# A change to a kernel

A Trainium2 kernel in raw Bass. Each change is traced through the code before it is run; then its result is given, and at the end why.

## The inputs

From the reference program:

~~~python
D_MODEL = 1024
BATCH = 1
SEQ = 1024
DEPTH = 1
PLE_DIM = 256
MIX_WIDTH = D_MODEL
POOL_WIDTH = MIX_WIDTH // 2
POOL_WINDOWS = (2, 4, 8, 16)
N_POOL_GROUPS = len(POOL_WINDOWS)
POOL_GROUP = POOL_WIDTH // N_POOL_GROUPS
HEAD_DIM = 64
ATTN_WIDTH = MIX_WIDTH - POOL_WIDTH
N_Q_HEADS = ATTN_WIDTH // HEAD_DIM
N_KV_HEADS = 2
GQA_GROUP = N_Q_HEADS // N_KV_HEADS
KV_WIDTH = N_KV_HEADS * HEAD_DIM
IN_WIDTH = POOL_WIDTH + ATTN_WIDTH + 2 * KV_WIDTH
WINDOW = 128
BLOCK = 128
D_FF = 4 * D_MODEL
LN_EPS = 1e-5
DEEPNORM_ALPHA = (2 * DEPTH) ** 0.25
DEEPNORM_BETA = (8 * DEPTH) ** -0.25
NEG_INF = -1e30
CHUNK = 64
N_PREV_CHUNKS = 8
BAND = (N_PREV_CHUNKS + 1) * CHUNK
H_A = 8
H_B = 8
W_A = H_A * HEAD_DIM
W_B = H_B * HEAD_DIM
W_MIX = W_A + W_B
W_IN = 3 * W_MIX
REL_CLIP = 128
SB_BLOCK = 128
D_FF_2 = 2816
CONV_WIDTH = 3
N_MOD = 6
EPS = 1e-6
_drawn_inputs = setup_inputs
def setup_inputs(seed=0):
    out = dict(first_inputs(seed))
    for name, value in second_inputs(seed + 1).items():
        if name != "x":
            out[name + "_2"] = value
    return out
def setup_inputs(seed=0):
    import zlib
    import numpy as np
    out = dict(_drawn_inputs(seed))
    spreads = {}
    factors = {'attn_sinks': 8.0, 'ln1_b': 2.676, 'b_ple_gate': 8.0, 'conv_b_2': 5.569}
    for name, (base, spread) in spreads.items():
        noise = np.random.default_rng([zlib.crc32(name.encode()), seed]).standard_normal(out[name].shape)
        drawn = base * np.exp(spread * noise) if base else spread * noise
        out[name] = __import__('jax').numpy.asarray(drawn.astype(out[name].dtype))
    for name, factor in factors.items():
        out[name] = (out[name] * factor).astype(out[name].dtype)
    return out
~~~

## The kernel

This version passes the check below. Parts that the changes do not touch are left out, as marked.

~~~python
import concourse.bass as bass
from concourse import mybir
from contextlib import ExitStack
F32 = mybir.dt.float32
F32R = mybir.dt.float32r
I32 = mybir.dt.int32
ALU = mybir.AluOpType
ACT = mybir.ActivationFunctionType
ds = bass.ds
P = 128
D = 1024
S = 1024
KT = D // P
RT = S // P
HB = 512
# ... lines 16 to 18 left out
QSCALE = 0.125
# ... lines 20 to 23 left out
BIG = 1e30
# ... lines 25 to 42 left out
        rows, at = [], list(loads)
# ... lines 44 to 58 left out
SEG = stream_table()
class Chain:
    def __init__(self, eng, sem):
        self.eng, self.sem, self.base, self.n, self.at = eng, sem, 0, 0, None
    def enter(self, i, per, first=0):
        self.base += self.n - first * per
        self.at, self.per, self.n = i, per, 0
    def leave(self, times):
        assert self.n == self.per, (self.n, self.per)
        self.base, self.at, self.n = self.base + times * self.per, None, 0
    def link(self, ins):
        ins.then_inc(self.sem, 1)
        self.n += 1
        if self.at is None:
            self.eng.wait_ge(self.sem, self.base + self.n)
        else:
            self.eng.wait_ge(self.sem, self.at * self.per + (self.base + self.n))
def build(nc, x, p, w_in, w_pool, pool_scale, attn_sinks, w_out, ln1_g, ln1_b, w_ff1, w_ff2,
# ... lines 77 to 83 left out
    with ctx:
        ctx.enter_context(nc.allow_non_contiguous_dma("per-feature vectors go to partitions"))
        def sem(name):
            return ctx.enter_context(nc.semaphore(name))
# ... lines 88 to 92 left out
        def place(name, shape, dt, at):
            return nc.alloc_sbuf_tensor_at(name, shape, dt, offset=at)
        KB = 1024
        R_T = region(64 * KB)
        R_A = region(32 * KB)
        R_H = region(32 * KB)
        R_M = region(32 * KB)
        R_S = region(20 * KB)
        R_W = region(10 * KB)
        R_B = region(26 * KB + 64)
        def small(name, shape, dt=F32):
            n = 4
            for s_ in shape[1:]:
                n *= s_
            return place(name, shape, dt, region((n + 31) // 32 * 32))
# ... lines 108 to 112 left out
        hid_hi = place("hid_hi", [P, 4, S], F32R, R_H)
        hid_lo = place("hid_lo", [P, 4, S], F32R, R_H + 16 * KB)
        rows2 = place("rows2", [P, RT, D], F32, R_H)
        rows3 = place("rows3", [P, RT, D], F32, R_M)
        p_rows = place("p_rows", [P, RT, 256], F32, R_H + 8 * KB)
        mv_hi = place("mv_hi", [P, 4, D], F32R, R_M)
        mv_lo = place("mv_lo", [P, 4, D], F32R, R_M + 16 * KB)
        def qkv_set(name, q_at, kv_at):
            return dict(
# ... lines 122 to 130 stand in the diff
        mw_hi = place("mw_hi", [P, 4, D], F32R, R_H)
        mw_lo = place("mw_lo", [P, 4, D], F32R, R_H + 16 * KB)
        st_hi = place("st_hi", [P, 2, 10, P], F32R, R_S)
        st_lo = place("st_lo", [P, 2, 10, P], F32R, R_S + 10 * KB)
        raw = place("raw", [P, 2, 10 * P], F32, R_W)
        evac = place("evac", [P, 2, S], F32, R_B)
        turned_f = place("turned_f", [P, 4, HB], F32, R_B)
        row_a = place("row_a", [P, D], F32, R_B + 8 * KB)
        row_b = place("row_b", [P, D], F32, R_B + 12 * KB)
# ... lines 140 to 147 left out
        wq_lo = place("wq_lo", [P, KT, P], F32R, R_H + 12 * KB)
        mod_T = place("mod_T", [P, 4, HB], F32, R_H + 16 * KB)
        sq_sum = place("sq_sum", [P, S], F32, R_H + 24 * KB)
        rdiag = place("rdiag", [P, RT, P], F32, R_H + 28 * KB)
        AW = 6 * D // 8
        ada_raw = place("ada_raw", [P, 2, AW], F32, R_B + 16 * KB)
        ada_acc = place("ada_acc", [P, AW], F32, R_B + 22 * KB)
        gated1 = place("gated1", [P, D], F32, R_B + 16 * KB)
        gated2 = place("gated2", [P, D], F32, R_B + 8 * KB)
# ... lines 157 to 163 stand in the diff
        pT1_hi = place("pT1_hi", [P, RT * 2 * P], F32R, R_B + 8 * KB)
        pT1_lo = place("pT1_lo", [P, RT * 2 * P], F32R, R_B + 16 * KB)
        logit1 = place("logit1", [P, 3, 2 * P + 4], F32, R_H)
        prob1 = place("prob1", [P, RING, 2 * P + 4], F32, R_H + 3200)
        NA = WA * P
        prob2 = place("prob2", [P, 2, NA], F32, R_B)
        pT2_hi = place("pT2_hi", [P, 2, NA], F32R, R_B + 5 * KB)
        pT2_lo = place("pT2_lo", [P, 2, NA], F32R, R_B + 10 * KB)
        bias2 = [place(f"bias2{b}", [P, 2, NA], F32, R_B + (15 + 5 * b) * KB) for b in range(2)]
# ... lines 173 to 197 left out
        c_act = small("c_act", [P, 8])
        pscale = small("pscale", [P, 4])
        b_gate = small("b_gate", [P, 8])
        gab = small("gab", [P, 8])
        cw = small("cw", [P, 3, 44])
        cb = small("cb", [P, 44])
        rsq_a = small("rsq_a", [P, 8])
        rsq_b = small("rsq_b", [P, 8])
        rsq_m = small("rsq_m", [P, 8])
# ... lines 207 to 212 stand in the diff
        std = small("std", [P, 2])
        rstd = small("rstd", [P, 1])
        nmr = small("nmr", [P, 1])
        ssq = small("ssq", [P, 16])
        rms = small("rms", [P, 16])
        rinv = small("rinv", [P, 16])
        mx = small("mx", [P, 16])
        nmx = small("nmx", [P, 16])
        den = small("den", [P, 16])
# ... lines 222 to 226 left out
        pd = ctx.enter_context(nc.psum_tensor("pd", [P, 2, 2 * HB], F32))
# ... lines 228 to 238 left out
        t_free = sem("t_free")
        x_used = sem("x_used")
# ... lines 241 to 248 left out
        jb_done = sem("jb_done")
        jb_hi = sem("jb_hi")
        jb_lo = sem("jb_lo")
# ... lines 252 to 255 left out
        x_back = [sem(f"x_back{r}") for r in range(RT)]
        base_consts = sem("base_consts")
        consts = sem("consts")
        gsetup = sem("gsetup")
# ... lines 260 to 267 left out
        s_done = sem("s_done")
        nm_ready = sem("nm_ready")
        p_ready = sem("p_ready")
# ... lines 271 to 379 left out
        NJ1, NJ2, NL2 = len(JOBS1), len(JOBS2), 6
# ... lines 381 to 407 left out
            return [job[:4] for job in stick_jobs(s) if job[4] == KT - 1]
        PLAN1 = job_plan(JOBS1, 0, 14, 16)
        N1 = 64
        PLAN_A = pair_plan()
        N2 = 64
        ALONE = [("V", 0), ("Q", 0), ("V", 1), ("Q", 1), ("K", 0), ("K", 1), ("T", 0), ("T", 1)]
# ... lines 414 to 422 stand in the diff
            if n > 4:
                return pd[:, :, :].rearrange("p a b -> p (a b)")[:, HB + hh * 896:HB + hh * 896 + n * P]
            return pd[:, 1, hh * HB:hh * HB + n * P]
        def ended(part):
            return [(e, kind, half) for e, kind, half, k in part if k == KT - 1]
        def unit_of(name, i, c):
            seg = SEG[name]
            u, slot, load, t = seg["rows"][c]
            def val(per, base):
# ... lines 432 to 462 left out
        def _(sp):
# ... lines 464 to 549 left out
            def in2_load(name, base, i, c):
                _, slot, _, _ = SEG[name]["rows"][c]
# ... lines 552 to 578 left out
            def up_load(name, i, c, base, t, m):
                _, slot, _, _ = SEG[name]["rows"][c]
# ... lines 581 to 611 left out
        def _(pool):
            def split(name, i, c):
                seg = SEG[name]
                u, slot, load, t = seg["rows"][c]
                g, size = UN[name] + c, 8 * P
                at = 0 if i is None else i
                def val(per, base):
                    return base if i is None else at * per + base
                pool.wait_ge(raw_in[slot], val(seg["per"][slot], load))
                if u == "M":
                    m = sum(r_[0] == "M" for r_ in seg["rows"][:c])
                    j, ch = m % 4, CH[name] + m // 4
                    if name == "out" and m == 0:
                        pool.wait_ge(s_done, 48)
                    if name == "out" and m >= 4:
                        if m == 4:
                            pool.wait_ge(pv_done, 64)
                        hi, lo = mw_hi[:, j, :], mw_lo[:, j, :]
                    else:
                        if j == 0 and ch > 0:
                            pool.wait_ge(m_rows, val(8, 8 * ch))
                        hi, lo = mv_hi[:, j, :], mv_lo[:, j, :]
                else:
                    T = TILE[name] + t
                    if name == "in2a" and (i, c) == (0, 2):
                        pool.wait_ge(tile_done, TILE["in2a"])
                        pool.wait_ge(ple_done, KT)
                    elif name in ("in2a", "in2b"):
                        w = T - TILE["in2a"] - 2
                        pool.wait_ge(jb_done, val(2 * NJ2, 4 * NJ1 + NJ2 * (w // 3) + 2 * (w % 3) + 2))
                    elif name == "in" and T >= 8:
                        pool.wait_ge(jb_done, NJ1 * (T - 7))
                    elif i is not None or T >= 2:
                        pool.wait_ge(tile_done, val(seg["tiles"], T - 1))
                    at_slot = (T + 1) % 2 if name in ("in2a", "in2b") else T % 2
                    hi = st_hi[:, at_slot, 0:size // P, :].rearrange("p k n -> p (k n)")
                    lo = st_lo[:, at_slot, 0:size // P, :].rearrange("p k n -> p (k n)")
                src = raw[:, slot, 0:size]
                nk = size // P
                pool.tensor_tensor(hi.rearrange("p (k n) -> p k n", n=P), src.rearrange("p (k n) -> p k n", n=P),
                                   ones[:, :].unsqueeze(1).to_broadcast([P, nk, P]), ALU.mult).then_inc(split_hi, 1)
                pool.wait_ge(split_hi, val(seg["units"], g + 1))
                pool.tensor_tensor(lo, src, hi.bitcast(F32), ALU.subtract).then_inc(w_ready, 1)
            g_n = [0]
            def then(ins):
                g_n[0] += 1
                ins.then_inc(gsetup, 1)
            then(pool.memset(ident[:, :], 0.0))
            then(pool.memset(ones[:, :], 1.0))
            then(pool.memset(drop[:, :], 0.0))
            then(pool.memset(eps[:, 0:1], LN_EPS))
            then(pool.memset(eps[:, 1:2], RMS_EPS))
# ... lines 664 to 670 stand in the diff
                                    base=0, pattern=[[-1, P]], channel_multiplier=1))
            pool.wait_ge(gsetup, g_n[0])
            pool.sem_inc(base_consts, 1)
# ... lines 674 to 688 stand in the diff
            for c in range(2):
                split("ffa", None, c)
            pool.wait_ge(w_ready, UN["in2a"] + 2)
            def add_squares(side, totals, sem_, landed, pairs=range(4)):
                for n in range(4 * pairs[0], 4 * pairs[-1] + 4):
                    pair, half, part = n // 4, n % 4 // 2, n % 2
                    f, total = out_features(side, pair, half)[:, part * 2 * P:(part + 1) * 2 * P], totals[n % 4]
                    pool.wait_ge(landed, 4 * pair + 2 * half + 2)
                    if n < 4:
                        pool.tensor_tensor(total[:, :], f, f, ALU.mult).then_inc(sem_, 1)
                    else:
                        pool.wait_ge(sem_, max(2 * n - 4, 4))
                        pool.tensor_tensor(sq_pair[:, :], f, f, ALU.mult).then_inc(sem_, 1)
# ... lines 702 to 710 left out
        def _(pe):
            pe.wait_ge(base_consts, 1)
            def passes(out_ap, a_hi, a_lo, b_hi, b_lo, start, stop, check=False):
                pe.matmul(out_ap, a_hi, b_hi, start=start, stop=False, skip_group_check=check)
                pe.matmul(out_ap, a_hi, b_lo, start=False, stop=False, skip_group_check=check)
                return pe.matmul(out_ap, a_lo, b_hi, start=False, stop=stop, skip_group_check=check)
# ... lines 717 to 828 left out
            def v_rows(t):
                pe.wait_ge(t_free, t + 1)
# ... lines 831 to 838 left out
            def jobs1(j, part):
                for e, _, half, k in part:
                    if k == 0:
                        if half == 0:
                            pe.wait_ge(w_ready, 7 + j)
                        if j:
                            pe.wait_ge(jb_lo, NJ1 * j + e - 1)
                    last = product(half, j % 2, half, k)
                    if k == KT - 1:
                        last.then_inc(jb_done, 1)
            def jobs2(i, q, part):
                for e, kind, half, k in part:
                    if k == 0 or kind == "T":
                        if kind != "T" and half == 0:
                            pe.wait_ge(w_ready, i * 6 + (UN["in2a"] + 3 * q + e // 2 + 1))
                        if q < 5:
                            if e in (1, 2):
                                pe.wait_ge(jb_hi, i * (2 * NJ2) + (4 * NJ1 + NJ2 * q + e))
                            else:
                                pe.wait_ge(jb_lo, i * (2 * NL2) + (4 * NJ1 + NL2 * q + max(e - 2, 0)))
                        elif (q, e) == (5, 0):
                            pe.wait_ge(jb_lo, i * (2 * NL2) + (4 * NJ1 + NL2 * q))
                        elif e in (2, 3):
                            pe.wait_ge(jb_hi, i * (2 * NJ2) + (4 * NJ1 + NJ2 * q + e - 1))
                        elif e < 2:
                            pe.wait_ge(jb_lo, i * (2 * NL2) + (4 * NJ1 + NL2 * q + e - 1))
                        else:
                            pe.wait_ge(jb_lo, i * (2 * NL2) + (4 * NJ1 + NL2 * q + e - 3))
# ... lines 867 to 873 left out
                    if k == KT - 1:
                        last.then_inc(jb_done, 1)
            def jobs3(s):
                for q, e, kind, half, k in stick_jobs(s):
                    hi, lo, bank = 4 * NJ1 + NJ2 * q, 4 * NJ1 + NL2 * q, BANK3[e]
                    if kind == "T":
                        pe.wait_ge(jb_hi, hi + e)
# ... lines 881 to 883 left out
                    else:
                        if k == 0:
# ... lines 886 to 888 left out
                            pe.wait_ge(jb_lo, lo + done)
                        last = product(bank, (3 * q + "QKV".index(kind) + 1) % 2, half, k)
                    if k == KT - 1:
                        last.then_inc(jb_done, 1)
# ... lines 893 to 898 left out
                    pool_mix(t - 1)
            v_rows(5)
            pe.wait_ge(t_free, 6)
            for part in PLAN1[1]:
                jobs1(0, part)
            def nothing(s=0):
# ... lines 905 to 919 stand in the diff
                if g >= 2:
                    pe.wait_ge(pt_lo_s, g - 1)
                for j in range(n):
                    last = pe.transpose(pt[:, 2 + g % 2, j * P:(j + 1) * P],
# ... lines 924 to 930 stand in the diff
                              pT1_hi[:, col:col + n * P], pT1_lo[:, col:col + n * P], first, False, True)
            def outputs1(g):
                j, hh, qt, _ = step1(g)
                f = g // 8
                if g == 0:
                    pe.wait_ge(x_used, 6)
# ... lines 937 to 944 left out
                    last = values1(hh, kt, 4, 1, kt * 2 * P + P, True)
                else:
                    last = values1(hh, kt, kt, 2, kt * 2 * P, kt == 0)
                if qt == 7:
                    last = values1(hh, 7, 7, 1, 7 * 2 * P, False)
# ... lines 950 to 956 stand in the diff
                if g + 2 < N1:
                    scores1(g + 2)
                if g >= 5:
                    outputs1(g - 5)
                if g < 48:
                    jobs1(g // 16 + 1, PLAN1[1][g % 16])
# ... lines 963 to 1013 left out
            def ff_chunk(i, last=False):
                for j in (2, 3):
                    chunk_tile("ff", i, j, 4, 4, T_FF, 8 * CH["ff"] if j < 3 else None)
                if not last:
                    chunk_tile("ff", i, 4, 4, 4, T_FF)
                    pe.wait_ge(x_used, i * 4 + (T_FF + 4))
                    pe.wait_ge(w_ready, i * 8 + (UN["ff"] + 4))
                    for r in range(RT):
                        if r < 2:
                            pe.wait_ge(t_free, i * 4 + (T_FF + 4 + r))
# ... lines 1024 to 1026 left out
                else:
                    def waits(r):
                        pe.wait_ge(t_free, i * 4 + (T_FF + 4 - r))
                        pe.wait_ge(m_free, i * 8 + (8 * CH["ff"] + r - 1))
                        if r:
                            pe.wait_ge(x_used, i * 4 + (T_FF + 3))
                            pe.wait_ge(w_ready, UN["ffb"] + 4)
                    early_rows(i, CH["ff"], "ffb", 4, waits, lambda: pe.wait_ge(x_used, i * 4 + (T_FF + 4)))
# ... lines 1035 to 1134 left out
            def scores2(z0):
                pair, _, qt, n = step2(z0)
# ... lines 1137 to 1142 left out
                def term(hh, m, c0, c1):
                    b, k0 = slice(64 * hh, 64 * hh + 64), (qt - n + 1) * P
# ... lines 1145 to 1211 left out
            def scores3(z0):
                pair, _, qt, c, nt, kt0 = stick_step(z0)
# ... lines 1214 to 1218 left out
                k0 = kt0 * P
# ... lines 1220 to 1227 left out
                if c == 0:
                    for hh in range(2):
                        pe.matmul(o[hh][:, (nt - 1) * P:nt * P], ident_r[:, :], drop_r[:, :], start=False, stop=True,
                                  skip_group_check=True).then_inc(b_s, 1)
# ... lines 1232 to 1240 left out
            def outputs3(z):
# ... lines 1242 to 1251 left out
                for j in range(nt):
# ... lines 1253 to 1256 left out
                    last = pe.matmul(o, v_lo, w_hi, start=False, stop=j == nt - 1 and c == qt // 4,
                                     skip_group_check=True)
# ... lines 1259 to 1317 left out
            def up_chunk(i, name, nh, first, last=False):
# ... lines 1319 to 1323 left out
                if not last:
                    pe.wait_ge(x_used, at * per + ready)
                    pe.wait_ge(w_ready, at * SEG[name]["units"] + (UN[name] + nh))
                    for r in range(RT):
                        if r < 2:
                            pe.wait_ge(t_free, at * per + (ready + r))
                        row(r, at, CH[name], hid_hi, hid_lo, 0, nh, (mv_hi, mv_lo))
                else:
                    def waits(r):
                        pe.wait_ge(t_free, ready - r)
                        pe.wait_ge(m_free, 8 * CH[name] + r - 1)
                        if r:
                            pe.wait_ge(x_used, ready - 2)
                            pe.wait_ge(w_ready, UN[name] + nh)
                    early_rows(0, CH[name], name, nh, waits, lambda: pe.wait_ge(x_used, ready))
# ... lines 1339 to 1346 left out
        def _(act):
# ... lines 1348 to 1355 left out
            def tp_plain(name, n, hi_of):
                for b in n:
                    job = TPJ[name] + b
                    act.wait_ge(tp_done, job + 1)
                    act.activation(hi_of(b), pt[:, job % 4, :], ACT.Copy).then_inc(tp_hi, 1)
            def tp_scaled(name, scale_of, bias_of):
                for b in range(16):
# ... lines 1363 to 1367 left out
                    bias = bias_of(kt) if bias_of else 0.0
                    act.activation(evac[:, 0, (b % 2) * HB:(b % 2 + 1) * HB], pt[:, job % 4, :], ACT.Identity,
                                   bias=bias, scale=scale_of(kt)).then_inc(tp_hi, 1)
# ... lines 1371 to 1375 left out
            def tile_out(i, per, t, buf, func=ACT.Copy, **kw):
                act.wait_ge(tile_done, i * per + (t + 1))
                if not isinstance(i, int) or t + per * i >= 2:
                    act.wait_ge(x_used, i * per + (t - 1))
                act.activation(buf[:, t % 2, :], pd[:, t % 2, :], func, **kw).then_inc(t_free, 1)
            tp_plain("x", range(16), to_actT(8))
            act.wait_ge(vecs, 16 * 4)
            act.activation(c_act[:, :], c_col[:, :], ACT.Sigmoid).then_inc(c_ready, 1)
            for t in range(5):
                tile_out(0, 0, t, evac_att)
                if t:
                    act.wait_ge(pool_mm, t)
# ... lines 1388 to 1393 stand in the diff
                    act.wait_ge(*landed)
                    if u == 17:
                        act.wait_ge(w_ready, UN["in2a"] + 17)
                    act.activation(hi, src, ACT.Copy).then_inc(split_hi, 1)
            def job_hi(i, n, kv, ends, q, q_slot=0, one=False):
                for e, kind, half in ends:
                    act.wait_ge(jb_done, i * (2 * NJ2) + (n + e + 1))
                    bank = 0 if one else BANK3[e] if q is not None and q != "alone" and q >= 5 else half
                    src = pd[:, q_slot if kind == "Q" else 0, bank * HB:(bank + 1) * HB]
                    cols = slice(half * HB, (half + 1) * HB)
                    if kind == "V":
                        act.activation(v_cols[:, cols], src, ACT.Copy).then_inc(jb_hi, 1)
                    elif kind == "T":
                        act.activation(kv["v"][:, 4 * half:4 * half + 4, 0, :, :],
                                       src.rearrange("p (r h c) -> p r h c", h=2, c=64), ACT.Copy).then_inc(jb_hi, 1)
                    elif kind == "Q":
                        act.activation(kv["q"][0][:, cols], src, ACT.Copy, scale=QSCALE).then_inc(jb_hi, 1)
                    else:
                        act.activation(kv["k"][0][:, cols], src, ACT.Copy).then_inc(jb_hi, 1)
            def value_hi(j):
                act.wait_ge(o_evac, 4 * j + 4)
# ... lines 1415 to 1421 stand in the diff
                    act.activation(actT_hi[:, s // 2, :], ypool[:, s // 2, :], ACT.Copy).then_inc(yp_hi, 1)
            def exps1(g):
                n, s = step1(g)[3] * P, g % 16
                act.wait_ge(nm_ready, g + 1)
# ... lines 1426 to 1432 stand in the diff
                act.activation(prob1[:, g % RING, 0:n], prob1[:, g % RING, 0:n], ACT.Copy,
                               scale=rinv[:, s:s + 1]).then_inc(scaled, 1)
            def parts1(g):
                qt, n = step1(g)[2:]
                f = g // 8
                act.wait_ge(pt_done, g + 1)
                if f:
                    act.wait_ge(ov_done, 7 * (f - 1) + min(qt + 1, 7))
                c0 = (2 * qt + 1 - n) * P
                act.activation(pT1_hi[:, c0:c0 + n * P], pt[:, 2 + g % 2, 0:n * P], ACT.Copy)\
                    .then_inc(pt_hi_s, 1)
            def evac1(f, half):
                j, hh = f // 2, f % 2
                b = slice(64 * hh, 64 * hh + 64)
# ... lines 1447 to 1453 stand in the diff
                if 49 <= g <= N1:
                    scale1(g - 1)
                if 3 <= g < N1 + 3:
                    parts1(g - 3)
                    beside1((g - 3) // 16, (g - 3) % 16)
# ... lines 1459 to 1464 left out
            act.sem_inc(t_free, 4)
# ... lines 1466 to 1469 left out
            def std_of(n):
                act.wait_ge(stat_in, n + 1)
                act.activation(std[:, n % 2:n % 2 + 1], mv2[:, n % 2, 1:2], ACT.Sqrt, bias=eps[:, 0:1]).then_inc(std_done, 1)
            def turned_rows(name, bs, cols):
                for b in bs:
# ... lines 1475 to 1481 left out
                    if b % 2:
                        act.activation(actT_hi[:, kt, b // 8 * HB:(b // 8 + 1) * HB], pt[:, job % 4, :], ACT.Identity,
                                       bias=bk, scale=gk).then_inc(tp_odd, 1)
            def norm_rows(name, base, cols):
                for r in range(RT):
                    std_of(base + r)
                    act.wait_ge(shift_rdy, base + r + 1)
                    act.activation(acc[:, r, :], acc[:, r, :], ACT.Identity, bias=nmx[:, r:r + 1],
                                   scale=rinv[:, r:r + 1]).then_inc(row_done, 1)
# ... lines 1491 to 1493 left out
            def weight_hi(name, i, c):
                hi, _, src, free, landed, _ = unit_of(name, i, c)
# ... lines 1496 to 1498 left out
                act.activation(hi, src, ACT.Copy).then_inc(split_hi, 1)
# ... lines 1500 to 1530 left out
            def gate_sig(c):
# ... lines 1532 to 1534 left out
                act.activation(gate_s[:, c % 2, :], pd[:, c % 2, :], ACT.Sigmoid, bias=b_gate[:, c:c + 1])\
                    .then_inc(t_free, 1)
# ... lines 1537 to 1588 left out
            def last_root(half):
                act.wait_ge(sq_rows, half + 1)
                act.activation(rms[:, 4 * half:4 * half + 4], pd[:, 0, half * HB:half * HB + 4], ACT.Sqrt,
                               bias=eps[:, 1:2], scale=1.0 / D).then_inc(rms_rows, 1)
# ... lines 1593 to 1622 left out
            def exps2(z):
                s, n = col2(z), step2(z)[3] * P
                act.wait_ge(nm_ready, N1 + z + 1)
                act.activation(prob2[:, z % 2, 0:n], prob2[:, z % 2, 0:n], ACT.Exp, bias=nmx[:, s:s + 1],
                               accum_out=den[:, s:s + 1]).then_inc(p_ready, 1)
# ... lines 1628 to 1633 left out
            for z in range(N2 + 2):
                if 2 <= z < N2 + 2:
                    parts2(z - 2)
                if 1 <= z <= N2:
                    q, part = 1 + (z - 1) // 16, ended(PLAN_A[(z - 1) % 16])
# ... lines 1639 to 1669 left out
            def mix_weight_hi(c):
                hi, _, src, free, landed, _ = unit_of("out2", None, c)
# ... lines 1672 to 1675 left out
            def beside3(s):
                if 2 <= s < 10:
                    if s > 2:
                        act.wait_ge(oa_sq, s - 2)
                    act.activation(oa_junk[:, :], rows2[:, s - 2, 0:HB], ACT.Square,
                                   accum_out=ssq[:, s - 2:s - 1]).then_inc(oa_sq, 1)
# ... lines 1682 to 1758 left out
            act.wait_ge(x_used, T_UP + 44)
            act.dma_start(row_g[:, :], spread(final_g_2, 0, D)).then_inc(g_in, 16)
            for r in range(RT):
                act.wait_ge(row_done, 16 + r + 1)
                act.activation(sq_junk[:, :], acc[:, r, :], ACT.Square,
                               accum_out=ssq[:, r:r + 1]).then_inc(sq_done, 1)
# ... lines 1765 to 1768 left out
        def _(dve):
            ch = Chain(dve, vchain)
            link = ch.link
            def split(hi, lo, src, sem_):
                link(dve.tensor_copy(hi, src))
                dve.tensor_tensor(lo, src, hi.bitcast(F32), ALU.subtract).then_inc(sem_, 1)
# ... lines 1775 to 1791 left out
            dve.tensor_tensor(c_act[:, :], c_act[:, :], c_col[:, :], ALU.mult).then_inc(ada_used, 2)
            for g in range(4):
                dve.wait_ge(t_free, g + 1)
# ... lines 1795 to 1803 left out
                link(dve.tensor_tensor(src[:, 0:w], src[:, 0:w], wcount[:, 0:w], ALU.mult))
                link(dve.tensor_tensor(src[:, 0:w], src[:, 0:w], u[:, 0:w], ALU.subtract))
                link(dve.scalar_tensor_tensor(out=src[:, w:S], in0=src[:, w:S], scalar=1.0 / w, in1=u[:, w:S],
                                              op0=ALU.mult, op1=ALU.subtract))
                dve.sem_inc(x_used, 1)
                if g:
# ... lines 1810 to 1819 stand in the diff
                    dve.wait_ge(split_hi, n)
                    dve.tensor_tensor(lo, src, hi.bitcast(F32), ALU.subtract).then_inc(w_ready, 1)
            def job_lo(i, n, kv, ends, q, q_slot=0, one=False):
                for e, kind, half in ends:
                    if kind == "V":
                        continue
                    dve.wait_ge(jb_hi, i * (2 * NJ2) + (n + e + 1))
                    bank = 0 if one else BANK3[e] if q is not None and q != "alone" and q >= 5 else half
                    src = pd[:, q_slot if kind == "Q" else 0, bank * HB:(bank + 1) * HB]
                    cols = slice(half * HB, (half + 1) * HB)
                    if kind == "Q":
                        hi, lo = kv["q"]
                        dve.scalar_tensor_tensor(out=lo[:, cols], in0=src, scalar=QSCALE, in1=hi[:, cols].bitcast(F32),
                                                 op0=ALU.mult, op1=ALU.subtract).then_inc(jb_lo, 1)
                    elif kind == "K":
                        hi, lo = kv["k"]
                        dve.tensor_tensor(lo[:, cols], src, hi[:, cols].bitcast(F32), ALU.subtract).then_inc(jb_lo, 1)
                    else:
                        v = kv["v"][:, 4 * half:4 * half + 4, :, :, :]
                        dve.tensor_tensor(v[:, :, 1, :, :], src.rearrange("p (r h c) -> p r h c", h=2, c=64),
                                          v[:, :, 0, :, :].bitcast(F32), ALU.subtract).then_inc(jb_lo, 1)
            def value_lo(j):
                dve.wait_ge(oc_hi, j + 1)
                dve.tensor_tensor(actT_lo[:, 4 + j, :], o1T[:, j, :], actT_hi[:, 4 + j, :].bitcast(F32),
# ... lines 1844 to 1850 stand in the diff
                    dve.tensor_tensor(actT_lo[:, g, :], ypool[:, g, :], actT_hi[:, g, :].bitcast(F32),
                                      ALU.subtract).then_inc(yp_lo, 1)
            def top1(g):
                j, hh, qt, n = step1(g)
                s = g % 16
                dve.wait_ge(s_done, g + 1)
                if g >= 3:
                    dve.wait_ge(p_ready, g - 2)
# ... lines 1859 to 1868 stand in the diff
                dve.wait_ge(p_ready, g + 1)
                if g >= 48:
                    dve.reciprocal(rinv[:, s:s + 1], den[:, s:s + 1]).then_inc(rinv1_rdy, 1)
                    return
                link(dve.reciprocal(rinv[:, s:s + 1], den[:, s:s + 1]))
                dve.tensor_scalar(prob1[:, g % RING, 0:n], prob1[:, g % RING, 0:n], rinv[:, s:s + 1], None,
                                  ALU.mult).then_inc(scaled, 1)
            def low1(g):
                qt, n = step1(g)[2:]
                dve.wait_ge(pt_hi_s, g + 1)
                c0 = (2 * qt + 1 - n) * P
# ... lines 1880 to 1888 stand in the diff
                if 1 <= g <= N1:
                    scale1(g - 1)
                if g >= 4:
                    low1(g - 4)
                    beside1((g - 4) // 16, (g - 4) % 16)
            for j in range(4):
                value_lo(j)
            dve.sem_inc(x_used, 4)
# ... lines 1897 to 1902 left out
            def shift(r, n):
                dve.wait_ge(std_done, n)
                link(dve.reciprocal(rinv[:, r:r + 1], std[:, r % 2:r % 2 + 1]))
                dve.scalar_tensor_tensor(out=nmx[:, r:r + 1], in0=mv2[:, r % 2, 0:1], scalar=-1.0,
                                         in1=rinv[:, r:r + 1], op0=ALU.mult, op1=ALU.mult).then_inc(shift_rdy, 1)
            odd = [0]
            def turned_lo(name, bs):
                for b in bs:
                    job, kt = TPJ[name] + b, b % 8
                    c = slice(b // 8 * HB, (b // 8 + 1) * HB)
                    if b % 2:
                        odd[0] += 1
                        dve.wait_ge(tp_odd, odd[0])
                        dve.tensor_tensor(actT_lo[:, kt, c], turned_f[:, b % 4, :], actT_hi[:, kt, c].bitcast(F32),
                                          ALU.subtract).then_inc(tp_lo, 1)
# ... lines 1918 to 1951 left out
            def weight_lo(name, i, c):
                hi, lo, src, _, _, n = unit_of(name, i, c)
                dve.wait_ge(split_hi, n)
                dve.tensor_tensor(lo, src, hi.bitcast(F32), ALU.subtract).then_inc(w_ready, 1)
            def ada_step(i, k):
                dve.wait_ge(ada_in[k % 2], i * 64 + 16 * (k // 2 + 1))
                if k == 0:
                    ins = dve.tensor_scalar(ada_acc[:, :], ada_raw[:, 0, :], c_act[:, 0:1], None, ALU.mult)
                else:
                    dve.wait_ge(ada_used, i * 8 + (k + 2))
                    ins = dve.scalar_tensor_tensor(out=ada_acc[:, :], in0=ada_raw[:, k % 2, :],
                                                   scalar=c_act[:, k:k + 1], in1=ada_acc[:, :],
                                                   op0=ALU.mult, op1=ALU.add)
                ins.then_inc(ada_used, 1)
# ... lines 1966 to 2090 left out
            def top2(z):
                pair, hh, _, n = step2(z)
# ... lines 2093 to 2098 left out
                link(dve.tensor_tensor_reduce(out=prob2[:, z % 2, 0:n], in0=x,
                                              in1=bias2[pair % 2][:, hh, NA - n:NA], scale=1.0,
                                              scalar=-3e38, op0=ALU.add, op1=ALU.max,
                                              accum_out=mx[:, s:s + 1]))
# ... lines 2103 to 2126 left out
            for z in range(N2 + 4):
# ... lines 2128 to 2131 left out
                if 1 <= z <= N2:
                    q, part = 1 + (z - 1) // 16, ended(PLAN_A[(z - 1) % 16])
# ... lines 2134 to 2172 left out
            def mix_weight_lo(c):
                hi, lo, src, _, _, n = unit_of("out2", None, c)
# ... lines 2175 to 2271 left out
            def up_tiles(i, name, nh, first, f0, last=False):
                at = 0 if i is None else i
                per = 0 if i is None else 8
                for j in range(nh):
                    dve.wait_ge(x_used, at * per + (first + 2 * j))
                    for v in range(2):
# ... lines 2278 to 2285 left out
                        ins = dve.scalar_tensor_tensor(out=y[:, 2:S], in0=u[:, 0:S - 2], scalar=cw[:, 0, ds(f, 1)],
# ... lines 2287 to 2336 left out
def kernel(**inputs):
# ... lines 2338 to 2343 left out
    for name in _INS:
# ... lines 2345 to 2349 left out
        args.append(nc.dram_tensor(f"in_{name}", a.shape, _mybir.dt.from_np(a.dtype), kind="ExternalInput").ap())
    args.append(nc.dram_tensor("out_0", (1, S, D), F32, kind="ExternalOutput").ap())
# ... lines 2352 to 2354 left out
~~~

## The check

Each version is built for the chip and then run in the instruction-level simulator with its race detector on. The run must end, and the outputs must be finite and agree with the reference within bounds. A version can fail by a data race, a semaphore race, a deadlock, NaN or inf, wrong values, a read of memory that it has not written, or a refusal by the build. The simulator fills memory that was never written with NaN and refuses most reads of bytes that still belong to an earlier tile.

## Change 1, to the kernel above

~~~diff
--- before.py
+++ after.py
@@ -122,9 +122,11 @@
                 q=(place(f"q_hi{name}", [P, S], F32R, q_at), place(f"q_lo{name}", [P, S], F32R, q_at + 4 * KB)),
                 k=(place(f"k_hi{name}", [P, S], F32R, kv_at), place(f"k_lo{name}", [P, S], F32R, kv_at + 4 * KB)),
                 v=place(f"v{name}", [P, RT, 2, 2, 64], F32R, kv_at + 8 * KB))
-        att1 = [qkv_set("1a", R_M, R_H + 8 * KB)]
-        att1.append(dict(att1[0], q=(place("q_hi1b", [P, S], F32R, R_H + 24 * KB),
-                                     place("q_lo1b", [P, S], F32R, R_H + 28 * KB))))
+        q1 = [(place(f"q_a1{n}", [P, S], F32R, at), place(f"q_b1{n}", [P, S], F32R, at + 4 * KB))
+              for n, at in enumerate((R_M, R_H + 24 * KB))]
+        k_both = (place("k_both_a", [P, S], F32R, R_H + 8 * KB), place("k_both_b", [P, S], F32R, R_H + 12 * KB))
+        k_rest = (place("k_rest_a", [P, S], F32R, R_B), place("k_rest_b", [P, S], F32R, R_B + 4 * KB))
+        v1 = place("v1a", [P, RT, 2, 2, 64], F32R, R_H + 16 * KB)
         att2 = [qkv_set("2a", R_M, R_M + 8 * KB), qkv_set("2b", R_A, R_A + 8 * KB)]
         evac_att = place("evac_att", [P, 2, S], F32, R_M + 24 * KB)
         v_cols = place("v_cols", [P, S], F32, R_A + 24 * KB)
@@ -157,7 +159,7 @@
         cv = place("cv", [P, 2, S], F32, R_B + 16 * KB)
         sq_junk = place("sq_junk", [P, D], F32, R_B + 20 * KB)
         row_g = place("row_g", [P, D], F32, R_B + 16 * KB)
-        bias1 = place("bias1", [P, 8, 2 * P], F32, R_B)
+        bias1 = place("bias1", [P, 2, 2 * P], F32, R_B + 24 * KB)
         sums = place("sums", [P, 2, S], F32, R_B + 8 * KB)
         d_hi = place("d_hi", [P, S], F32R, R_B + 16 * KB)
         d_lo = place("d_lo", [P, S], F32R, R_B + 20 * KB)
@@ -207,6 +209,7 @@
         rsq_v = small("rsq_v", [P, 8])
         rsq_t = small("rsq_t", [P, 8])
         sink = small("sink", [P, 8])
+        steep = small("steep", [P, 8])
         wcount = small("wcount", [P, 16])
         stats = small("stats", [P, 2, 6])
         mv2 = small("mv2", [P, 2, 2])
@@ -414,9 +417,13 @@
         def step1(g):
             j, s = g // 16, g % 16
             return j, s // 8, s % 8, min(s % 8, 1) + 1
+        def head1(g):
+            return g // 16 + 4 * (g % 16 // 8)
         def step2(z):
             qt = z % 16 // 2
             return z // 16, z % 2, qt, min(qt, WA - 1) + 1
+        def slope(h):
+            return 2.0 ** -(h + 1)
         def col2(z):
             return 8 * (z % 2) + z % 16 // 2
         def logits2(hh, n):
@@ -664,7 +671,7 @@
             then(pool.iota(wcnt_i[:, :], pattern=[[1, 16]], base=1, channel_multiplier=0))
             then(pool.iota(bias1[:, 0, :].bitcast(I32), pattern=[[1, 2 * P]], base=-P, channel_multiplier=-1))
             pool.wait_ge(gsetup, g_n[0])
-            then(pool.tensor_copy(bias1[:, 7, :], bias1[:, 0, :].bitcast(I32)))
+            then(pool.tensor_copy(bias1[:, 1, :], bias1[:, 0, :].bitcast(I32)))
             then(pool.affine_select(out=ident[:, :], in_=ident[:, :], compare_op=ALU.not_equal, fill=1.0,
                                     base=0, pattern=[[-1, P]], channel_multiplier=1))
             then(pool.affine_select(out=drop[:, :], in_=drop[:, :], compare_op=ALU.is_gt, fill=-BIG,
@@ -674,15 +681,17 @@
             split("in", None, 0)
             split("in", None, 1)
             for h in range(8):
-                if h == 7:
-                    pool.wait_ge(gsetup, g_n[0])
-                then(pool.tensor_scalar(bias1[:, h, :], bias1[:, 7, :], 2.0 ** -(h + 1), None, ALU.mult))
+                then(pool.memset(steep[:, h:h + 1], 1.0 / slope(h)))
             pool.wait_ge(gsetup, g_n[0])
-            then(pool.affine_select(out=bias1[:, :, :], in_=bias1[:, :, :], compare_op=ALU.is_ge, fill=-BIG,
-                                    base=P, pattern=[[0, 8], [-1, 2 * P]], channel_multiplier=1))
+            then(pool.memset(k_rest[0][64:128, :].bitcast(F32), 0.0))
             pool.wait_ge(gsetup, g_n[0])
-            pool.affine_select(out=bias1[:, :, :], in_=bias1[:, :, :], compare_op=ALU.is_gt, fill=-BIG,
-                               base=0, pattern=[[0, 8], [1, 2 * P]], channel_multiplier=-1).then_inc(consts, 1)
+            then(pool.memset(k_rest[1][0:64, :].bitcast(F32), 0.0))
+            pool.wait_ge(gsetup, g_n[0])
+            then(pool.affine_select(out=bias1[:, 1, :], in_=bias1[:, 1, :], compare_op=ALU.is_ge, fill=-BIG,
+                                    base=P, pattern=[[-1, 2 * P]], channel_multiplier=1))
+            pool.wait_ge(gsetup, g_n[0])
+            pool.affine_select(out=bias1[:, 1, :], in_=bias1[:, 1, :], compare_op=ALU.is_gt, fill=-BIG,
+                               base=0, pattern=[[1, 2 * P]], channel_multiplier=-1).then_inc(consts, 1)
             for name in ("in", "out"):
                 for c in range(2 if name == "in" else 0, SEG[name]["units"]):
                     split(name, None, c)
@@ -905,15 +914,15 @@
                 pass
             def scores1(g):
                 j, hh, qt, n = step1(g)
-                (q_hi, q_lo), (k_hi, k_lo) = att1[j % 2]["q"], att1[j % 2]["k"]
                 if g >= 2:
                     pe.wait_ge(nm_ready, g - 1)
                 if hh == 0 and qt in (0, 4):
                     pe.wait_ge(jb_lo, NJ1 * j + 1 + qt // 4)
-                b, k0 = slice(64 * hh, 64 * hh + 64), (qt + 1 - n) * P
-                passes(pd[:, 1, g % 2 * HB:g % 2 * HB + n * P], q_hi[b, qt * P:(qt + 1) * P],
-                       q_lo[b, qt * P:(qt + 1) * P], k_hi[b, k0:k0 + n * P],
-                       k_lo[b, k0:k0 + n * P], True, True, True).then_inc(s_done, 1)
+                q, k0 = q1[j % 2][hh][:, qt * P:(qt + 1) * P], (qt + 1 - n) * P
+                o = pd[:, 1, g % 2 * HB:g % 2 * HB + n * P]
+                pe.matmul(o, q, k_both[hh][:, k0:k0 + n * P], start=True, stop=False, skip_group_check=True)
+                pe.matmul(o, q, k_rest[hh][:, k0:k0 + n * P], start=False, stop=True, skip_group_check=True)\
+                    .then_inc(s_done, 1)
             def turn1(g):
                 n = step1(g)[3]
                 pe.wait_ge(scaled, g + 1)
@@ -924,7 +933,7 @@
                                         prob1[:, g % RING, j * P:(j + 1) * P], ident[:, :])
                 last.then_inc(pt_done, 1)
             def values1(hh, kt, q, n, col, first):
-                v = att1[0]["v"]
+                v = v1
                 return passes(pt[:, q // 4, (q % 4) * P:(q % 4 + n) * P],
                               v[:, kt, 0, :, :].rearrange("p a b -> p (a b)"),
                               v[:, kt, 1, :, :].rearrange("p a b -> p (a b)"),
@@ -950,7 +959,7 @@
                 last.then_inc(ov_done, 1)
             def steady(n):
                 for _ in range(n):
-                    pe.matmul(pd[:, 0, 0:HB], att1[0]["k"][0][:, 0:P], att1[0]["k"][0][:, 0:HB], start=True, stop=True)
+                    pe.matmul(pd[:, 0, 0:HB], k_both[0][:, 0:P], k_both[0][:, 0:HB], start=True, stop=True)
             scores1(0)
             scores1(1)
             for g in range(N1 + 5):
@@ -1388,6 +1397,16 @@
                     act.activation(ypool[:, t - 1, :], pt[:, 0:2, :].rearrange("p a b -> p (a b)"), ACT.Copy,
                                    scale=pscale[:, t - 1:t]).then_inc(pool_out, 1)
             tile_out(0, 0, 5, evac_att)
+            act.wait_ge(t_free, 5)
+            act.activation(k_both[0][64:128, :], evac_att[0:64, 0, :], ACT.Copy)
+            act.activation(k_both[1][0:64, :], evac_att[64:128, 0, :], ACT.Copy)
+            def queries_hi(j, ends):
+                for e, _, half in ends:
+                    c, (qa, qb) = slice(half * HB, (half + 1) * HB), q1[j % 2]
+                    act.wait_ge(jb_done, NJ1 * j + e + 1)
+                    act.activation(qa[0:64, c], pd[0:64, 0, c], ACT.Copy, scale=QSCALE / slope(j))
+                    act.activation(qb[64:128, c], pd[64:128, 0, c], ACT.Copy, scale=QSCALE / slope(j + 4))\
+                        .then_inc(jb_hi, 1)
             def stick_weight_hi(u):
                 if u is not None:
                     hi, _, src, landed, _ = stick_unit(u)
@@ -1415,7 +1434,7 @@
                 act.activation(actT_hi[:, 4 + j, :], o1T[:, j, :], ACT.Copy).then_inc(oc_hi, 1)
             def beside1(j, s):
                 if j < 3:
-                    job_hi(0, NJ1 * (j + 1), att1[(j + 1) % 2], ended(PLAN1[1][s]), None)
+                    queries_hi(j + 1, ended(PLAN1[1][s]))
                 elif s < 8 and s % 2 == 0:
                     if s == 0:
                         act.wait_ge(jb_done, 4 * NJ1)
@@ -1426,7 +1445,7 @@
                 if g >= RING:
                     act.wait_ge(pt_done, g + 1 - RING)
                 act.activation(prob1[:, g % RING, 0:n + 1], logit1[:, g % 3, 0:n + 1], ACT.Exp,
-                               bias=nmx[:, s:s + 1], accum_out=den[:, s:s + 1]).then_inc(p_ready, 1)
+                               bias=nmx[:, s:s + 1], scale=slope(head1(g)), accum_out=den[:, s:s + 1]).then_inc(p_ready, 1)
             def scale1(g):
                 n, s = step1(g)[3] * P, g % 16
                 act.wait_ge(rinv1_rdy, g - 47)
@@ -1447,7 +1466,7 @@
                 act.wait_ge(ov_done, 7 * f + (7 if half else 4))
                 act.activation(o1T[b, j, half * HB:(half + 1) * HB], pt[b, half, :], ACT.Copy).then_inc(o_evac, 1)
             for part in PLAN1[1]:
-                job_hi(0, 0, att1[0], ended(part), None)
+                queries_hi(0, ended(part))
             for g in range(N1 + 7):
                 if g < N1:
                     exps1(g)
@@ -1810,10 +1829,25 @@
                     dve.wait_ge(pool_mm, g)
                 split(d_hi[:, :], d_lo[:, :], src, d_ready)
             dve.wait_ge(t_free, 5)
-            split(att1[0]["k"][0][:, :], att1[0]["k"][1][:, :], evac_att[:, 0, :], x_used)
+            own = (slice(0, 64), slice(64, 128))
+            for hh in range(2):
+                link(dve.tensor_copy(k_both[hh][own[hh], :], evac_att[own[hh], 0, :]))
+            for hh in range(2):
+                ins = dve.tensor_tensor(k_rest[hh][own[hh], :], evac_att[own[hh], 0, :],
+                                        k_both[hh][own[hh], :].bitcast(F32), ALU.subtract)
+            ins.then_inc(x_used, 1)
             dve.wait_ge(v_done, 1)
-            split(att1[0]["v"][:, :, 0, :, :], att1[0]["v"][:, :, 1, :, :],
+            split(v1[:, :, 0, :, :], v1[:, :, 1, :, :],
                   ptT.rearrange("p (r h c) -> p r h c", h=2, c=64), x_used)
+            def queries_lo(j, ends):
+                for e, _, half in ends:
+                    c, (qa, qb) = slice(half * HB, (half + 1) * HB), q1[j % 2]
+                    dve.wait_ge(jb_hi, NJ1 * j + e + 1)
+                    dve.scalar_tensor_tensor(out=qa[64:128, c], in0=pd[0:64, 0, c], scalar=QSCALE / slope(j),
+                                             in1=qa[0:64, c].bitcast(F32), op0=ALU.mult, op1=ALU.subtract)
+                    dve.scalar_tensor_tensor(out=qb[0:64, c], in0=pd[64:128, 0, c], scalar=QSCALE / slope(j + 4),
+                                             in1=qb[64:128, c].bitcast(F32), op0=ALU.mult, op1=ALU.subtract)\
+                        .then_inc(jb_lo, 1)
             def stick_weight_lo(u):
                 if u is not None:
                     hi, lo, src, _, n = stick_unit(u)
@@ -1844,7 +1878,7 @@
                                   ALU.subtract).then_inc(oc_lo, 1)
             def beside1(j, s):
                 if j < 3:
-                    job_lo(0, NJ1 * (j + 1), att1[(j + 1) % 2], ended(PLAN1[1][s]), None)
+                    queries_lo(j + 1, ended(PLAN1[1][s]))
                 elif s < 8 and s % 2 == 0:
                     g = s // 2
                     dve.wait_ge(yp_hi, g + 1)
@@ -1859,10 +1893,10 @@
                 dve.tensor_copy(logit1[:, g % 3, n * P:n * P + 1], sink[:, j + 4 * hh:j + 4 * hh + 1])
                 link(dve.tensor_tensor_reduce(out=logit1[:, g % 3, 0:n * P],
                                               in0=pd[:, 1, g % 2 * HB:g % 2 * HB + n * P],
-                                              in1=bias1[:, j + 4 * hh, (2 - n) * P:2 * P], scale=1.0,
+                                              in1=bias1[:, 1, (2 - n) * P:2 * P], scale=1.0,
                                               scalar=-3e38, op0=ALU.add, op1=ALU.max,
                                               accum_out=mx[:, s:s + 1]))
-                dve.tensor_scalar(nmx[:, s:s + 1], mx[:, s:s + 1], sink[:, j + 4 * hh:j + 4 * hh + 1], -1.0,
+                dve.tensor_scalar(nmx[:, s:s + 1], mx[:, s:s + 1], sink[:, j + 4 * hh:j + 4 * hh + 1], -slope(j + 4 * hh),
                                   ALU.max, ALU.mult).then_inc(nm_ready, 1)
             def scale1(g):
                 n, s = step1(g)[3] * P, g % 16
@@ -1880,9 +1914,10 @@
                 dve.tensor_tensor(pT1_lo[:, c0:c0 + n * P], pt[:, 2 + g % 2, 0:n * P],
                                   pT1_hi[:, c0:c0 + n * P].bitcast(F32), ALU.subtract).then_inc(pt_lo_s, 1)
             dve.wait_ge(consts, 1)
+            link(dve.tensor_tensor(sink[:, :], sink[:, :], steep[:, :], ALU.mult))
             dve.wait_ge(pool_mm, 4)
             for part in PLAN1[1]:
-                job_lo(0, 0, att1[0], ended(part), None)
+                queries_lo(0, ended(part))
             for g in range(N1 + 4):
                 if g < N1:
                     top1(g)
~~~

### Trace

1. Hunks, in order.
- H1: `att1` is replaced by `q1` (R_M, R_H+24K), `k_both` (R_H+8K, +12K), `k_rest` (R_B, R_B+4K) and `v1` (R_H+16K).
- H2: `bias1` shrinks to [P,2,256] and moves to R_B+24K.
- H3: new `steep` [P,8].
- H4: helpers `head1`, `slope`.
- H5: the iota is cast into `bias1[:,1,:]`.
- H6: Pool memsets `steep` and half of each `k_rest`; the selects act on plane 1; semaphores `gsetup`, `consts`.
- H7: `scores1` becomes two K=128 matmuls into `pd[:,1,...]`.
- H8, H9: `values1` uses `v1`, `steady` uses `k_both[0]`.
- H10: ScalarE writes the crossed halves of `k_both`; new `queries_hi`.
- H11 to H13: calls to `queries_hi`; the Exp gets `scale=slope(head1(g))`.
- H14: VectorE writes the own halves of `k_both` and `k_rest`; new `queries_lo`.
- H15 to H17: `top1` uses plane 1 and `-slope`; `sink` is multiplied by `steep`; calls to `queries_lo`.

2. Space. `bias1` covers R_B+24576 to R_B+26624, and the region holds 26·1024+64 = 26688 bytes, so 64 bytes stay spare. `k_rest` takes R_B+0 to 8K, the old place of `bias1`; `sums` and `pT1_hi` start at +8K, and `d_lo` and `pT1_lo` end at +24K. `logit1` ends at 3120, below `prob1` at 3200. `steep` adds 32 bytes. Lines 140 to 147 hold further placements and are left out.

3. Does `ada_acc` (R_B+22K to 25K) collide with the new `bias1`? `ada_step` is defined after the attention loop on VectorE, and `top1` is the last reader of `bias1` on that queue. The call sites are left out; the printed order puts them later.

4. Arithmetic, head block 0. `qa` rows 0:64 hold hi, rows 64:128 hold lo. `k_both[0]` holds k_hi in both halves, so the first matmul gives (hi+lo)·k_hi. `k_rest[0]` holds k_lo over zeros, so the second adds hi·k_lo. These are the three terms of `passes`. For block 1, `qb` is lo over hi, `k_both[1]` is k_hi twice, `k_rest[1]` is zeros over k_lo; the same three terms result. Flags are `start=True` then `start=False` on one bank, as an accumulation group needs.

5. Scaling. With h = j+4·hh, the queries carry QSCALE/slope(h), so the logit is s/slope + d, with d the negated raw distance or -1e30. The Exp computes slope·logit − slope·max(mx, sink/slope), which equals s + slope·d minus the true maximum. For g=0, h=0; g=25 gives j=1, hh=1, `head1` = 1+4 = 5; g=63 gives 7. The sink column becomes sink·2^(h+1) and the Exp scale undoes it. A masked entry gives at worst -1e30/256, which still vanishes. All factors are powers of two, so the hi/lo split stays exact.

6. `steep` and the zero halves. Each memset raises `gsetup`, Pool waits for the full `g_n[0]` before the selects, and the last select raises `consts`. VectorE has `dve.wait_ge(consts, 1)` before it reads `steep` and before `queries_lo(0)`, which raises `jb_lo`; `scores1(0)` waits on `jb_lo`. The zeros therefore reach TensorE in order. The `link` on the `sink` product covers the reads in `top1`. VectorE and Pool write disjoint partition halves of `k_rest`.

7. Who orders the crossed copies before TensorE? The two `act.activation(k_both...)` carry no increment. `queries_hi(0)` follows on the same queue and raises `jb_hi`, then `jb_lo` follows, then `scores1(0)` waits `jb_lo >= 1`. The Trainium skill, page "PSUM — Partial Sum Buffer", calls the ScalarE queue strict FIFO and says that engine-attached updates fire on completion of their own instruction; it does not state that an earlier instruction has completed then. The same pattern appears in `queries_hi` and `queries_lo`, where only the second instruction raises the semaphore and `qa` comes from the first. This is a residual risk, resting on in-order retirement within one engine.

8. Is `evac_att[:,0,:]` protected while ScalarE reads it? The slot is t%2, so tiles 0, 2, 4 use slot 0 and tile 5 uses slot 1. `act.wait_ge(t_free, 5)` covers the write of tile 4. No later `tile_out` in the printed loop writes slot 0. VectorE reads the same slot, read against read in SBUF. A later reuse of R_M+24K by `mv_lo` (units m<4 of "out") waits `s_done >= 48`, which lies behind `jb_hi` through step 7. In the passing code `x_used` released this buffer; now `x_used` no longer covers the ScalarE reads, but the printed reuse does not depend on it.

9. Semaphore counts. `x_used`: the removed `split` raised it once, `ins.then_inc(x_used, 1)` raises it once. `jb_hi` and `jb_lo`: one increment per ended job, as before, with the same thresholds, since `i=0` and `n = NJ1*j`. The `vchain` count grows by two, and `Chain` counts itself.

10. PSUM. `queries_hi` reads `pd[:,0,c]`, bank `half`, after `jb_done`; `queries_lo` reads it after `jb_hi`; `jobs1` rewrites it after `jb_lo >= NJ1*j+e-1`. The three engines keep their former order per bank. Each `scalar_tensor_tensor` has one PSUM input.

11. Are the shifted operands legal? ScalarE copies partitions 0:64 to 64:128 and back; VectorE writes `qa[64:128]` from inputs at 0:64 and `qb[0:64]` from inputs at 64:128. The Trainium skill, page "VectorE: DVE Perf Modes", says the back end compares the start partitions of SBUF inputs; here only `in1` is in SBUF, and the `k_rest` subtraction has both inputs at `own[hh]`. That page's model also gives the output its own start quadrant. For 64-partition shifts on ScalarE the Trainium skill does not say; starts are 0 and 64, both quadrant-aligned.

12. Float32r operands. `k_rest` is consumed by a float32r matmul, while its zero halves are written through `.bitcast(F32)`. The value zero is exact in either type. Whether the build objects to such a producer is not decided by a printed line.

13. Reuse of `q1`. Queries j+1 go to set (j+1)%2 during head pair j. `qb` is now read only by steps hh=1 and `qa` by hh=0, a subset in time of the former reads of both buffers over all 16 steps. The removed `job_hi`/`job_lo` calls take only waits that are reproduced. The removed `h == 7` wait guarded an in-place product that is gone; the wait at the end of the base setup covers the cast into plane 1.

14. Reuse of R_B+0..8K. Earlier printed users of these bytes before attention: none beyond the old `bias1`. Later users (`evac`, `turned_f`) formerly followed the last VectorE read of `bias1`; now the last reader is `scores1(63)` on TensorE, which precedes `top1(63)` through `s_done`, so that ordering still holds.

15. Weighing. No certain fault was found: values, counts and space agree. Possible faults rank as a refusal over step 11 or 12 first, since the build comes first, then a race report on the unsignalled writes of step 7. The riskiest new access is TensorE's read of the crossed `k_both` halves, closed by `pe.wait_ge(jb_lo, NJ1 * j + 1 + qt // 4)` through `jb_hi`. The forecast is a pass.

Verdict before the run: it passes the check (chance of passing: 66 in 100).

### Result

The version passed the check. It also gave the right result on a Trainium2 chip.

## Why change 1 passed

A near version failed with a data race:

~~~text
RaceCondition: Serialization hazard (Pool instruction with Q7 core 4 writing SBUF partitions 64-79 then Pool instruction with Q7 core 0 writing SBUF partitions 64-79): the earlier instruction is Pool instruction #27 and engine Pool is only synchronized with Pool instructions through #18 when the current instruction issues; two Q7 cores both reading, or both writing, the same 16 SBUF partitions at the same time can corrupt data and hang the Pool engine (seen on trn2 hardware). Make the Pool engine wait for the earlier instruction's completion before it issues the current one.
Earlier instruction:
[cut]
~~~

From that version to this one:

~~~diff
--- before.py
+++ after.py
@@ -683,6 +683,9 @@
             for h in range(8):
                 then(pool.memset(steep[:, h:h + 1], 1.0 / slope(h)))
+            pool.wait_ge(gsetup, g_n[0])
             then(pool.memset(k_rest[0][64:128, :].bitcast(F32), 0.0))
+            pool.wait_ge(gsetup, g_n[0])
             then(pool.memset(k_rest[1][0:64, :].bitcast(F32), 0.0))
+            pool.wait_ge(gsetup, g_n[0])
             then(pool.affine_select(out=bias1[:, 1, :], in_=bias1[:, 1, :], compare_op=ALU.is_ge, fill=-BIG,
                                     base=P, pattern=[[-1, 2 * P]], channel_multiplier=1))
~~~

The weakest place was the pair of new Pool memsets on halves of `k_rest`. The message states the rule: two Q7 cores that both write, or both read, the same 16 partitions at once can corrupt data and hang the engine, so Pool must wait for the earlier instruction to complete.

The message names cores and partitions, not code lines. Likely `pool.memset(steep[:, h:h + 1], ...)`, on all 128 partitions, is the write of core 4 to partitions 64-79, since core k owns 16k to 16k+15. Likely `pool.memset(k_rest[0][64:128, :].bitcast(F32), 0.0)` is the write of core 0, with cores counted from the operand's first partition. The tensors differ; only the partitions are shared.

The `pool.wait_ge(gsetup, g_n[0])` before that memset closes this pair. With cores counted that way, the `k_rest[1][0:64, :]` memset makes no such pair: its cores 0 to 3 write partitions 0 to 63, as they do in a full-width instruction, and the memset before it writes 64 to 127. The full-width `affine_select` likely does, since its core 4 writes 64-79 after core 0 of the `k_rest[0][64:128, :]` memset; either of the next two waits would close that pair. A version lacking only those two waits is not run.

The Trainium skill, page "GPSIMD Engine Reference", says consecutive Pool instructions are no barrier between cores. The Pool instructions printed in the earlier kernel all span 128 partitions, so each core kept its own.

The trace in hindsight. Steps 4, 5, 9 and 10 carried the forecast: the three product terms, the power-of-two scaling and the semaphore counts recount correctly, as does the 64-byte margin of step 2. Step 6 passed over the real risk: it used only the last `gsetup` wait, for ordering towards VectorE and TensorE, and never asked why a wait stands before each half-partition memset; step 15 ranked other accesses riskiest. The result settles the doubts of steps 11 and 12 (the build accepted both, and the chip result was right) and of step 7 for the checker. Steps 2, 3 and 14 rested partly on left-out lines.

To carry over. When a change adds a Pool instruction whose operand starts at a partition other than 0, such as `[64:128]`, check for a wait on the Pool completion semaphore between it and its Pool neighbours on both sides, even where they write different tensors.
